# A change to a kernel

A Trainium2 kernel in raw Bass for eight cores. Each change is traced through the code before it is run; then its result is given, and at the end why.

## The inputs

From the reference program:

~~~python
D_MODEL = 1024
BATCH = 1
SEQ = 1024
DEPTH = 1
MEM_LEN = 256
MIX_WIDTH = D_MODEL
SGU_WIDTH = MIX_WIDTH // 2
SGU_GROUPS = 4
SGU_GROUP_DIM = SGU_WIDTH // SGU_GROUPS
CHUNK = 128
SB_WIDTH = MIX_WIDTH - SGU_WIDTH
SB_HEAD_DIM = 64
SB_HEADS = SB_WIDTH // SB_HEAD_DIM
Q_BLOCK = 128
XA_HEADS = 4
XA_HEAD_DIM = D_MODEL // XA_HEADS
D_FF = ((8 * D_MODEL // 3 + 127) // 128) * 128
IN_COLS = 2 * SGU_WIDTH + 3 * SB_WIDTH
EPS = 1e-6
kernel_name = "hybrid_sgu_stickbreaking_macaron_block"
_drawn_inputs = setup_inputs
def setup_inputs(seed: int = 0) -> dict:
    key = jax.random.key(seed)
    ks = iter(jax.random.split(key, 40))
    L, D, F = DEPTH, D_MODEL, D_FF
    def nrm(shape, scale):
        return jax.random.normal(next(ks), shape, jnp.float32) * scale
    def gain(shape):
        return 1.0 + nrm(shape, 0.02)
    return {
        "x": nrm((BATCH, SEQ, D), 1.0),
        "mem": nrm((BATCH, MEM_LEN, D), 1.0),
        "ffn1_pre_g": gain((L, D)),
        "ffn1_post_g": gain((L, D)),
        "ffn1_w_gate": nrm((L, D, F), D ** -0.5),
        "ffn1_w_up": nrm((L, D, F), D ** -0.5),
        "ffn1_w_down": nrm((L, F, D), F ** -0.5),
        "mix_pre_g": gain((L, D)),
        "mix_post_g": gain((L, D)),
        "w_in": nrm((L, D, IN_COLS), D ** -0.5),
        "sgu_norm_g": gain((L, SGU_GROUPS, SGU_GROUP_DIM)),
        "sgu_norm_b": nrm((L, SGU_GROUPS, SGU_GROUP_DIM), 0.02),
        "sgu_w_s": nrm((L, SGU_GROUPS, CHUNK, CHUNK), CHUNK ** -0.5),
        "sgu_b_s": 1.0 + nrm((L, SGU_GROUPS, CHUNK), 0.02),
        "sgu_out_g": gain((L, SGU_WIDTH)),
        "sb_out_g": gain((L, SB_WIDTH)),
        "w_out": nrm((L, MIX_WIDTH, D), MIX_WIDTH ** -0.5),
        "xa_pre_g": gain((L, D)),
        "xa_post_g": gain((L, D)),
        "mem_norm_g": gain((L, D)),
        "xa_w_q": nrm((L, D, XA_HEADS * XA_HEAD_DIM), D ** -0.5),
        "xa_w_kv": nrm((L, D, 2 * XA_HEADS * XA_HEAD_DIM), D ** -0.5),
        "xa_w_o": nrm((L, XA_HEADS * XA_HEAD_DIM, D), (XA_HEADS * XA_HEAD_DIM) ** -0.5),
        "ffn2_pre_g": gain((L, D)),
        "ffn2_post_g": gain((L, D)),
        "ffn2_w_gate": nrm((L, D, F), D ** -0.5),
        "ffn2_w_up": nrm((L, D, F), D ** -0.5),
        "ffn2_w_down": nrm((L, F, D), F ** -0.5),
        "final_norm_g": gain((L, D)),
    }
def setup_inputs(seed=0):
    import zlib
    import numpy as np
    out = dict(_drawn_inputs(seed))
    spreads = {}
    factors = {'ffn1_pre_g': 3.788,
     'ffn1_post_g': 5.889,
     'mix_pre_g': 3.41,
     'mix_post_g': 4.324,
     'sgu_norm_g': 8.0,
     'sgu_norm_b': 22.224,
     'sgu_b_s': 7.769,
     'sgu_out_g': 6.225,
     'sb_out_g': 5.747,
     'xa_pre_g': 5.025,
     'xa_post_g': 19.06,
     'mem_norm_g': 3.277,
     'ffn2_pre_g': 86.186,
     'ffn2_post_g': 176.425,
     'final_norm_g': 20.539}
    for name, (base, spread) in spreads.items():
        noise = np.random.default_rng([zlib.crc32(name.encode()), seed]).standard_normal(out[name].shape)
        drawn = base * np.exp(spread * noise) if base else spread * noise
        out[name] = __import__('jax').numpy.asarray(drawn.astype(out[name].dtype))
    for name, factor in factors.items():
        out[name] = (out[name] * factor).astype(out[name].dtype)
    return out
~~~

## The kernel

This version passes the check below. Parts that the changes do not touch are left out, as marked.

~~~python
from contextlib import ExitStack
import concourse.bass as bass
from concourse import mybir
ACT = mybir.ActivationFunctionType
ALU = mybir.AluOpType
AX = mybir.AxisListType
F32 = mybir.dt.float32
F32R = mybir.dt.float32r
BF16 = mybir.dt.bfloat16
CORES = 8
P = 128
BANK = 512
EPS = 1e-6
MASKED = -1e30
def build(nc, a, out):
    S, D = a["x"].shape
    M = a["mem"].shape[1]
    FF = a["ffn1_w_gate"].shape[2]
    G, CH = a["sgu_w_s"].shape[1:3]
    SW = a["sgu_out_g"].shape[1]
    GD = SW // G
    SBW = a["sb_out_g"].shape[1]
    HD = 64
    SBH = SBW // HD
    XHEADS = 4
    XHD = D // XHEADS
    NT = S // P
    OWN = NT - 1
    NK = D // P
    NM = M // P
    NF = FF // P
    CHUNKS = NF // 2
    UNITS = 2 * CHUNKS
    PAIRS = NT // 2
    SLOT = 2 * D
    HALF = S // 2
    COLS = 256
    K_GROUPS = 2 * SBW // P
    XK_BLOCKS = D // COLS
    U_COLS, VG_COLS, Q_COLS = 0, SW, 2 * SW
    K_COLS, V_COLS = 2 * SW + SBW, 2 * SW + 2 * SBW
    assert S == D == 1024 and NF % 2 == 0 and CH == P and GD == P and HALF == BANK == SW == SBW and NM == 2
# ... lines 43 to 48 stand in the diff
            return ctx.enter_context(nc.semaphore(name))
        def sems(stage, *names):
            return {n: sem(f"{stage}_{n}") for n in names}
        def sb(name, shape, dt=F32):
            return ctx.enter_context(nc.sbuf_tensor(name, shape, dt))
# ... lines 54 to 72 stand in the diff
        ws_t, = overlay(("ws_t", [P, G, P], F32))
        square_out = sb("square_out", [P, D], BF16)
        probs_t, = overlay(("probs_t", [P, D], F32))
# ... lines 76 to 83 stand in the diff
            ("m_hi", [P, NK, M], F32R), ("m_lo", [P, NK, M], F32R))
        ring_gh, _, ring_i = overlay(("ring_gh", [P, 2, 2, SLOT], F32), ("past_gh", [P, 2 * SLOT], F32),
                                     ("ring_i", [P, 2, SLOT], F32))
        ring_gh_r, _, ring_i_r = overlay(("ring_gh_r", [P, 2, 2, SLOT], F32R), ("past_gh_r", [P, 2 * SLOT], F32R),
# ... lines 88 to 93 stand in the diff
        ring_j, xq_row, xq_t, probs = overlay(
            ("ring_j", [P, 2, SLOT], F32), ("xq_row", [P, D], F32), ("xq_t", [P, NK, P], F32),
            ("probs", [P, XHEADS, M], F32))
        ring_j_r, own_gate, own_hid, own_hid_hi, own_hid_lo = overlay(
            ("ring_j_r", [P, 2, SLOT], F32R), ("own_gate", [P, 2, COLS], F32), ("own_hid", [P, 2, COLS], F32),
            ("own_hid_hi", [P, 2, COLS], F32R), ("own_hid_lo", [P, 2, COLS], F32R))
        y = sb("y", [P, NT, D])
        h_own = y[:, OWN, :]
        v_sb, = overlay(("v_sb", [P, NT, SBW], F32))
        ring_k, = overlay(("ring_k", [P, 2, SLOT], F32))
        ring_k_r, = overlay(("ring_k_r", [P, 2, SLOT], F32R))
        hid_ring, = overlay(("hid_ring", [P, 2, 2, S], F32))
        hid_ring_r = sb("hid_ring_r", [P, 2, 2, S], F32R)
        product_1, sum_2, sum_3 = overlay(("product_1", [P, HALF], F32), ("sum_2", [P, HALF], F32),
                                          ("sum_3", [P, HALF], F32))
        normed = sb("normed", [P, 2, D])
        projected = normed[:, 1, :]
        b12_raw, = overlay(("b12_raw", [P, 2, BANK], F32))
        gain_post = sb("gain_post", [P, D])
        gain_pre = sb("gain_pre", [P, D])
        ps = ctx.enter_context(nc.psum_tensor("ps", [P, 8, BANK], F32))
        def bank(b, n=1):
            return ps[:, b:b + n, :].rearrange("p b c -> p (b c)")
        def turn_bank(t):
            return bank(4 + 2 * (t % 2), 2)
        x_in = a["x"]
        hid_dram = nc.dram_tensor("hid_scratch", [CHUNKS, P, 2, S], F32, kind="Internal").ap()
        RIGHTS = ("b11", "b22", "t1", "t2", "t3", "t4", "b21")
        RIGHT_OF = {1: "b11", 2: "b21", 3: "b22", 4: "t4", 5: "t1", 6: "t2", 7: "t3"}
        SUM_OF = {5: 0, 6: 1, 7: 2, 3: 3}
        BANK_OF = {1: 1, 6: 1, 7: 1, 4: 1, 5: 2, 3: 2, 2: 0}
        GATHER_START = (1, 2, 5)
        products = [(1, 1)]
        for u in range(1, UNITS):
            products += [(u, 2), (u, 6), (u, 5), (u, 7)] + [(u + 1, 1)] * (u + 1 < UNITS) + [(u, 4), (u, 3)]
# ... lines 129 to 138 stand in the diff
                return block_sums[:, SUM_OF[p], :].rearrange("p (k c) -> p k c", c=P)
            k, c = {1: (0, 0), 2: (1, 0), 4: (1, 1)}[p]
            return unit_block(u, c, k)
        def unit_block(u, c, k):
            whole = unit_raw[:, u % 2, :].rearrange("p (k c) -> p k c", c=2 * P)
            return whole[:, k * NK // 2:(k + 1) * NK // 2, c * P:(c + 1) * P]
        def by_tiles(x):
            return x.rearrange("p (k c) -> p k c", c=P)
# ... lines 147 to 153 stand in the diff
        def first_bank(g, t):
            return bank(((2, 6), (2, 3))[g][t])
# ... lines 156 to 162 stand in the diff
        def t_place(p):
            return t_raw[:, (p + 1) % 2]
        FIRST = NT % GROUP
        GROUPS = [list(range(FIRST))] + [list(range(t, t + GROUP)) for t in range(FIRST, NT, GROUP)]
        PLACE = {t: (g, j) for g, tiles in enumerate(GROUPS) for j, t in enumerate(tiles)}
        def down_bank(g, j):
            return 6 - 2 * j if g == 0 else 2 * j
        def value_bank(t):
            return t % 4
        def hid_part(n, part, r=True):
            g = n // CHUNKS
            width = 2 * len(GROUPS[g]) * P
            return (hid_ring_r if r else hid_ring)[:, n % 2, part, 0:width]
        ring_mem = {"A": (ring_a[:, 0, :], ring_a_r[:, 1, :], ring_a_r[:, 0, :]),
                    "I": (ring_i[:, 0, :], ring_i_r[:, 1, :], ring_i_r[:, 0, :]),
                    "J": (ring_j[:, 0, :], ring_j_r[:, 1, :], ring_j_r[:, 0, :]),
                    "K": (ring_k[:, 0, :], ring_k_r[:, 1, :], ring_k_r[:, 0, :])}
        for j, name in enumerate("DEF"):
            ring_mem[name] = (ring_def[:, j, 0, :], ring_def_r[:, j, 1, :], ring_def_r[:, j, 0, :])
        for j, name in enumerate("GH"):
            ring_mem[name] = (ring_gh[:, j, 0, :], ring_gh_r[:, j, 1, :], ring_gh_r[:, j, 0, :])
        def block_cols(name, c0):
            w = a[name][0].rearrange("(k p) c -> p k c", p=P)
            half = NK // 2
            return lambda dst: [(dst.rearrange("p (k c) -> p k c", c=COLS)[:, i * half:(i + 1) * half, :],
                                 w[:, i * half:(i + 1) * half, c0:c0 + COLS]) for i in range(2)]
        def block_rows(name, k0, c0):
            w = a[name][0].rearrange("(k p) c -> p k c", p=P)
            return lambda dst: [(dst.rearrange("p (k c) -> p k c", c=BANK)[:, 2 * i:2 * i + 2, :],
                                 w[:, k0 + 2 * i:k0 + 2 * i + 2, c0:c0 + BANK]) for i in range(2)]
        def block_gate_up(k0, j):
            def parts(dst):
                dst = dst.rearrange("p (k g c) -> p k g c", g=2, c=COLS)
                return [(dst[:, :, i, :], a[f"ffn2_w_{n}"][0].rearrange("(k p) c -> p k c", p=P)
                         [:, k0:k0 + 4, j * COLS:(j + 1) * COLS]) for i, n in enumerate(("gate", "up"))]
            return parts
        def block_down(j):
            w = a["ffn2_w_down"][0].rearrange("(f p) c -> p f c", p=P)
            return lambda dst: [(dst[:, f * D:(f + 1) * D], w[:, 2 * j + f, :]) for f in range(2)]
        def block_first_down(i):
            w = a["ffn1_w_down"][0].rearrange("(f p) c -> p f c", p=P)
            return lambda dst: [(dst[:, f * D:(f + 1) * D], w[:, 2 * i + f, :]) for f in range(2)]
        stream = []
        def put(*blocks):
            stream.extend(blocks)
            return len(stream) - len(blocks)
        def both_halves(name, c0):
            return [block_rows(name, 4 * s, c0) for s in range(2)]
        N_FIRST_DOWN = put(*[block_first_down(i) for _ in GROUPS for i in range(CHUNKS)])
        N_V = put(*both_halves("w_in", V_COLS))
        N_K = put(*[block_cols("w_in", K_COLS + b * COLS) for b in range(SBW // COLS)])
        N_Q = put(*both_halves("w_in", Q_COLS))
        N_VG = put(*both_halves("w_in", VG_COLS))
        N_U = put(*both_halves("w_in", U_COLS))
        N_MK = [put(block_cols("xa_w_kv", 0)), put(block_cols("xa_w_kv", COLS))]
        N_MV = [put(*both_halves("xa_w_kv", D))]
        N_WO = put(*both_halves("w_out", 0), *both_halves("w_out", BANK))
        N_MK += [put(block_cols("xa_w_kv", b * COLS)) for b in range(2, XK_BLOCKS)]
        N_XQ = put(*both_halves("xa_w_q", 0), *both_halves("xa_w_q", BANK))
        N_MV.append(put(*both_halves("xa_w_kv", D + BANK)))
        N_XO = put(*both_halves("xa_w_o", 0), *both_halves("xa_w_o", BANK))
        N_GU = [put(block_gate_up(0, 0), block_gate_up(4, 0))]
        N_DOWN = []
        for j in range(CHUNKS):
            if j + 1 < CHUNKS:
                N_GU.append(put(block_gate_up(0, j + 1), block_gate_up(4, j + 1)))
            N_DOWN.append(put(block_down(j)))
        POOL_EARLY = [N_MK[1], N_MV[0], N_MV[0] + 1]
        POOL_LATE = N_DOWN[1:-1]
        POOL_SPLITS = POOL_EARLY + POOL_LATE
        places = list(("DGFEH" + "DAFE" * N_V)[:N_V] + "DA" + "FEDA" * 3 + "FEGHJK" + "DAFEGHJKDA"
                      + "FEGHIJKDA" * len(stream))
        places = places[:len(stream)]
        PREVIOUS = [max((m for m in range(n) if places[m] == places[n]), default=None) for n in range(len(stream))]
        USE = [places[:n].count(places[n]) for n in range(len(stream))]
        def ring_raw(n):
            return ring_mem[places[n]][0]
        def ring_hi(n):
            return ring_mem[places[n]][1]
        def ring_lo(n):
# ... lines 243 to 255 left out
        norm0 = sems("norm0", *PRE, "turned", "b_hi", "b_lo", "b12", "t_raw", "t_hi", "t_lo", "t_last")
# ... lines 257 to 264 left out
        mem_full = sem("mem_full")
        ffn = sems("ffn", "first_hi", "first_lo", "first", "left_hi", "left_lo", "sums", "product", "p1", "u2", "u3", "c11",
                   "c22", "c12", "gate", "hid", "stored", "hid_hi", "hid_lo", "down")
        mix = sems("mix", "v", "v_done", "k", "k_done", "q_done", "vg", "u", "bn", "stats", "rstd", "centred", "gained",
                   "vn", "mixed", "out_a", "const", "ws_raw", "masked", "ws_turned", "ws", "padded", "q_turned", "q_full")
        sb_att = sems("sb", "z", "beta", "keep", "suffix", "attn", "turned", "attn_t", "av")
        xkv = sems("xkv", "k", "k_done", "v", "v_done")
        xatt = sems("xatt", "q_done", "q_turned", "q_full", "logits", "max", "neg", "probs", "recip", "scaled", "turned",
                    "probs_t", "o", "o_hi", "o_full")
        out_rows = [sem(f"out_rows{cb}") for cb in range(2)]
        ffn2 = sems("ffn2", "half", "gate", "hid", "turned", "hid_hi", "hid_full")
        stored_out = sem("stored_out")
        block = ctx.enter_context(nc.Block())
        def last_tile_done(t):
            g, _ = PLACE[t]
            if t == GROUPS[g][-1]:
                return ring_used, (g + 1) * CHUNKS
            return ffn["down"], t - g + 1
        def value_done(t):
            return (ring_used, N_V + 2) if t == OWN else (mix["v"], t + 1)
        EARLY_KEYS = 4
        def mem_key_bank(j):
            return 7 if j < EARLY_KEYS else 6 + j % 2
        def mem_value_bank(cb, t):
            return (7, 3)[t] if cb == 0 else t
        @block.sync
        def _(sp):
            def x_tile_load(n):
                if n >= 4:
                    sp.wait_ge(norm0["normed"], n - 3)
                t = X_ORDER[n]
                sp.dma_start(x_rows[:, n % 4, :], x_in[t * P:(t + 1) * P, :]).then_inc(x_tile[n % 4], 16)
            def unit_load(u):
                if u == 2:
                    sp.wait_ge(ffn["first"], len(FIRST_PARTS))
                elif u > 2:
                    sp.wait_ge(ffn["left_lo"], NUMBER[u - 2, 4] + 1)
                    sp.wait_ge(ffn["sums"], 4 * (u - 2))
                w = a[f"ffn1_w_{('gate', 'up')[u % 2]}"][0].rearrange("(k p) c -> p k c", p=P)
                dst = unit_raw[:, u % 2, :].rearrange("p (k c) -> p k c", c=2 * P)
                for i in range(2):
                    k = slice(i * NK // 2, (i + 1) * NK // 2)
                    sp.dma_start(dst[:, k, :], w[:, k, u // 2 * 2 * P:(u // 2 + 1) * 2 * P]).then_inc(unit_full[u % 2], 16)
            def hid_store(i):
                sp.wait_ge(ffn["hid"], 4 * (i + 1))
                sp.dma_start(hid_dram[i], hid_out[:, :, :]).then_inc(ffn["stored"], 16)
            x_tile_load(0)
            sp.dma_start(gain_pre[:, :], a["ffn1_pre_g"].broadcast_to((P, D))).then_inc(norm0["gains"], 16)
            for n in range(1, 4):
                x_tile_load(n)
            unit_load(0)
            for n in range(4, NT):
                x_tile_load(n)
            unit_load(1)
            sp.dma_start(sgu_bc[:, 0, :], a["sgu_norm_g"][0].rearrange("(o g) d -> o (g d)", o=1)
                         .broadcast_to((P, SW))).then_inc(mix["const"], 16)
            sp.dma_start(sgu_bc[:, 1, :], a["sgu_norm_b"][0].rearrange("(o g) d -> o (g d)", o=1)
                         .broadcast_to((P, SW))).then_inc(mix["const"], 16)
            sp.dma_start(small[:, 0:G], a["sgu_b_s"][0].rearrange("g t -> t g"),
                         allow_slow_non_contiguous=True).then_inc(mix["const"], 16)
            for u in range(2, UNITS):
                unit_load(u)
                if u % 2 == 1:
                    hid_store(u // 2 - 1)
            def ring_load(n):
                if PREVIOUS[n] is not None:
                    sp.wait_ge(ring_used, PREVIOUS[n] + 1)
                for dst, src in stream[n](ring_raw(n)):
                    sp.dma_start(dst, src).then_inc(ring_full[places[n]], 16)
            def hid_load(n):
                g, i = divmod(n, CHUNKS)
                tiles = GROUPS[g]
                if n >= 2:
                    sp.wait_ge(ring_used, n - 1)
                src = hid_dram[i][:, :, tiles[0] * P:(tiles[-1] + 1) * P]
                sp.dma_start(hid_part(n, 0, False).rearrange("p (f t) -> p f t", f=2), src).then_inc(hid_full[n % 2], 16)
            sp.wait_ge(ffn["left_lo"], NUMBER[UNITS - 1, 4] + 1)
            sp.wait_ge(ffn["sums"], 4 * (UNITS - 1))
            ring_load(0)
            sp.wait_ge(ffn["product"], NUMBER[UNITS - 1, 2] + 1)
# ... lines 345 to 353 stand in the diff
            ring_load(5)
            hid_load(3)
            hid_store(CHUNKS - 1)
            hid_load(4)
            sp.wait_ge(ffn["stored"], 16 * CHUNKS)
            ring_load(6)
            for n in range(5, N_V):
                hid_load(n)
                ring_load(n + 2)
            first_g = places.index("G", N_K)
            ring_load(N_K)
            sp.wait_ge(norm1["normed"], NT - 1)
            sp.dma_start(ws_raw[:, :, :], a["sgu_w_s"][0].rearrange("g t s -> t g s")).then_inc(mix["ws_raw"], 16)
            sp.wait_ge(norm1["h"], NT)
            sp.dma_start(resid_a[:, :, :], a["mem"][0].rearrange("(t p) d -> p t d", p=P)).then_inc(mem_full, 16)
            for n in range(N_K + 1, first_g):
                ring_load(n)
            sp.wait_ge(sb_att["av"], SBH)
            for n in range(first_g, len(stream)):
                if n == places.index("I"):
                    sp.wait_ge(ring_used, N_MV[1] + 2)
                ring_load(n)
            for cb in range(2):
                at = slice(cb * BANK, (cb + 1) * BANK)
                sp.wait_ge(out_rows[cb], 1)
                sp.dma_start(out[:, at], projected[:, at]).then_inc(stored_out, 16)
            sp.wait_ge(stored_out, 32)
        CONSTANT_STEPS = 7
        own_steps = [CONSTANT_STEPS]
        def after(pool, op):
            own_steps[0] += 1
            op.then_inc(own_result, 1)
            pool.wait_ge(own_result, own_steps[0])
        def rstd_y(pool, s, t, width=D, n=None):
            pool.wait_ge(s["sum_y"], (t if n is None else n) + 1)
            after(pool, pool.tensor_scalar(sums[:, t:t + 1], sums[:, t:t + 1], 1.0 / width, EPS, ALU.mult, ALU.add))
            pool.tensor_tensor(rstd[:, t:t + 1], sums[:, t:t + 1], half_pow[:, 0:1], ALU.pow).then_inc(s["rstd_y"], 1)
        def rstd_h(pool, s, t, width=D, n=None):
            col = slice(NT + t, NT + t + 1)
            pool.wait_ge(s["sum_h"], (t if n is None else n) + 1)
            after(pool, pool.tensor_scalar(sums[:, col], sums[:, col], 1.0 / width, EPS, ALU.mult, ALU.add))
            pool.tensor_tensor(rstd[:, col], sums[:, col], half_pow[:, 0:1], ALU.pow).then_inc(s["rstd_h"], 1)
        @block.gpsimd
        def _(pool):
            pool.memset(half_pow[:, :], -0.5).then_inc(own_result, 1)
            pool.memset(ident[:, :], 0.0).then_inc(own_result, 1)
            pool.memset(ident_bf[:, :], 0.0).then_inc(own_result, 1)
            pool.memset(causal_neg[:, :], 0.0).then_inc(own_result, 1)
            pool.wait_ge(own_result, 4)
            for m in (ident, ident_bf):
                pool.affine_select(out=m[:, :], in_=m[:, :], compare_op=ALU.not_equal, fill=1.0, base=0,
                                   pattern=[[-1, P]], channel_multiplier=1).then_inc(own_result, 1)
            pool.affine_select(out=causal_neg[:, :], in_=causal_neg[:, :], compare_op=ALU.is_gt, fill=MASKED,
                               base=0, pattern=[[-1, P]], channel_multiplier=1).then_inc(own_result, 1)
            def block_sum(u, m):
                a11, a12, a21, a22 = (unit_block(u, c, k) for c in range(2) for k in range(2))
                s1, s2, s3, s4 = (by_tiles(block_sums[:, n, :]) for n in range(4))
                dst, x, z, op = ((s1, a21, a22, ALU.add), (s2, s1, a11, ALU.subtract),
                                 (s3, a11, a21, ALU.subtract), (s4, a12, s2, ALU.subtract))[m]
                if m == 0:
                    pool.wait_ge(unit_full[u % 2], 32 * (u // 2 + 1))
                if u > 1:
                    pool.wait_ge(ffn["left_lo"], NUMBER[u - 1, (5, 6, 7, 3)[m]] + 1)
                if m in (1, 3):
                    pool.wait_ge(ffn["sums"], 4 * (u - 1) + m)
                pool.tensor_tensor(dst, x, z, op).then_inc(ffn["sums"], 1)
            def x_sums(p):
                at = slice(p * P, (p + 1) * P)
                for m, name in enumerate(("t1", "t2", "t3", "t4")):
                    pool.wait_ge(norm0["t_hi"], 4 * p + m + 1)
                    pool.tensor_tensor(right(name, 1)[:, :, at], by_tiles(t_place(p)[:, m, :]),
                                       right(name, 0)[:, :, at].bitcast(F32), ALU.subtract).then_inc(norm0["t_lo"], 1)
            for n in range(4):
                rstd_h(pool, norm0, n)
            for b in range(2):
                pool.wait_ge(ffn["first_hi"], b + 1)
                pool.tensor_tensor(by_tiles(first_left(b, 1)), unit_block(0, b // 2, b % 2),
                                   by_tiles(first_left(b, 0).bitcast(F32)), ALU.subtract).then_inc(ffn["first_lo"], 1)
            for p in range(PAIRS - 1):
                for n in range(2 * p + 4, min(2 * p + 6, NT)):
# ... lines 434 to 458 left out
            pool.tensor_tensor(var, var, half_pow[:, 0:G], ALU.pow).then_inc(mix["rstd"], 1)
# ... lines 460 to 466 left out
            def own_rstd(k, col, summed, done):
# ... lines 468 to 472 left out
                pool.tensor_tensor(rstd[:, col:col + 1], both, half_pow[:, 0:1], ALU.pow).then_inc(own_norm[done], 1)
# ... lines 474 to 482 left out
        def _(act):
# ... lines 484 to 501 left out
            def x_square(n):
                act.wait_ge(x_tile[n % 4], 16 * (n // 4 + 1))
                square_sum(x_rows[:, n % 4, :], NT + n, norm0["sum_h"], n + 1)
            def x_blocks(p):
# ... lines 506 to 511 left out
                if p >= 2:
                    act.wait_ge(norm0["b_lo"], blocks_done(1))
                    act.wait_ge(norm0["t_raw"], 4 * (p - 1))
# ... lines 515 to 517 left out
                if p % 2:
# ... lines 519 to 523 left out
                    act.activation(b12_pairs(b12_split[:, 0]), b12_raw_pairs, ACT.Copy).then_inc(norm0["b_hi"], 1)
            def x_sums(p):
                at = slice(p * P, (p + 1) * P)
                for m, name in enumerate(("t1", "t2", "t3", "t4")):
                    act.wait_ge(norm0["t_raw"], 4 * p + m + 1)
                    act.activation(right(name, 0)[:, :, at], by_tiles(t_place(p)[:, m, :]), ACT.Copy)\
                       .then_inc(norm0["t_hi"], 1)
            def first_gate(part):
                g, t = FIRST_PARTS[part]
                act.wait_ge(ffn["first"], part + 1)
                act.activation(gate_act[:, :, g * 2 * P:(g + 1) * 2 * P].rearrange("p (c t) x -> p t c x", t=2)[:, t],
                               first_bank(g, t).rearrange("p (c x) -> p c x", c=2), ACT.Silu).then_inc(ffn["gate"], 1)
            def next_left_hi(q):
                u, p = products[q]
                if q >= LEFTS:
                    act.wait_ge(ffn["product"], q - LEFTS + 1)
                elif left_slot(q) == LEFTS // 2:
# ... lines 541 to 569 left out
            def gate_in_place(c, i, quarter):
                act.wait_ge(ffn[c], 2 * i)
                act.activation(gate_act[:, quarter, :], gate_act[:, quarter, :], ACT.Silu).then_inc(ffn["gate"], 1)
# ... lines 573 to 581 left out
            for q, (u, p) in enumerate(products):
                act.wait_ge(ffn["product"], q + 1)
# ... lines 584 to 595 left out
                if q + AHEAD < len(products):
                    next_left_hi(q + AHEAD)
                i = u // 2
                if u % 2 == 0:
                    if p == 6:
                        gate_in_place("c11", i, 0)
                    if p == 4:
                        gate_in_place("c22", i, 3)
                        act.wait_ge(ffn["hid"], 4 * i - 1)
                        act.activation(gate_act[:, 2, :], unit_bank(u, p), ACT.Silu).then_inc(ffn["gate"], 1)
                    if p == 3:
                        gate_in_place("c12", i, 1)
                if q == len(products) - 4:
                    next_hi(0)
                elif q == len(products) - 3:
# ... lines 611 to 613 left out
                elif q == len(products) - 2:
# ... lines 615 to 631 left out
            for n in range(N_V):
# ... lines 633 to 644 left out
                if n == 4:
                    act.wait_ge(ffn["left_lo"], len(products))
# ... lines 647 to 673 left out
            for idx in range(K_GROUPS):
# ... lines 675 to 677 left out
                act.activation(k_t[:, idx // 2, h * HALF:(h + 1) * HALF], bank(idx % 4), ACT.Copy).then_inc(mix["k_done"], 1)
# ... lines 679 to 733 left out
            def mem_values(cb, t):
                act.wait_ge(*((ring_used, N_MV[cb] + 2) if t else (xkv["v"], cb + 1)))
                act.activation(mem_v[:, t, cb * BANK:(cb + 1) * BANK], bank(mem_value_bank(cb, t)), ACT.Copy)\
                   .then_inc(xkv["v_done"], 1)
            def half_hi(s, n):
                cb = n % 2
                act.wait_ge(s["turned"], n + 1)
                act.activation(act_hi[:, cb * NK // 2:(cb + 1) * NK // 2, :],
                               bank(4 + cb).rearrange("p (k c) -> p k c", c=P), ACT.Copy).then_inc(s["x_hi"], 1)
            def own_square_y(k, cb, sem, done):
                act.wait_ge(sem, done)
                square_sum(bank(cb), Y_COL + 2 * k + cb, own_norm["sum_y"], 2 * k + cb + 1, BANK)
            def own_square_h(k, cb):
                act.wait_ge(own_norm["h"], 2 * k + cb + 1)
                square_sum(h_own[:, cb * BANK:(cb + 1) * BANK], H_COL + 2 * k + cb, own_norm["sum_h"], 2 * k + cb + 1, BANK)
# ... lines 749 to 774 left out
            for cb in range(2):
                act.wait_ge(ring_used, N_XQ + 2 * cb + 2)
                act.activation(xq_row[:, cb * BANK:(cb + 1) * BANK], bank(2 + cb), ACT.Copy, scale=rstd_n)\
# ... lines 778 to 788 left out
            for cb in range(2):
                act.wait_ge(xatt["o"], cb + 1)
                act.activation(act_hi[:, cb * NK // 2:(cb + 1) * NK // 2, :],
# ... lines 792 to 828 left out
            act.activation(projected[:, BANK:D], normed[:, 0, BANK:D], ACT.Copy,
                           scale=rstd[:, H_COL + 2 * NORM4:H_COL + 2 * NORM4 + 1]).then_inc(out_rows[1], 1)
        @block.vector
        def _(dve):
# ... lines 833 to 846 left out
            def x_normed(n):
# ... lines 848 to 850 left out
                dve.scalar_tensor_tensor(normed[:, n % 2, :], x_rows[:, n % 4, :], rstd[:, NT + n:NT + n + 1],
# ... lines 852 to 857 left out
            def x_sums(p):
# ... lines 859 to 864 left out
                dve.tensor_tensor(t1, b12_raw[:, p % 2, :], b11, ALU.subtract).then_inc(norm0["t_raw"], 1)
                dve.wait_ge(norm0["t_raw"], 4 * p + 1)
                dve.tensor_tensor(t2, b22, t1, ALU.subtract).then_inc(norm0["t_raw"], 1)
                dve.tensor_tensor(t3, b22, b12_raw[:, p % 2, :], ALU.subtract).then_inc(norm0["t_raw"], 1)
                dve.wait_ge(norm0["t_raw"], 4 * p + 2)
                dve.tensor_tensor(t4, b21, t2, ALU.subtract).then_inc(norm0["t_raw"], 1)
# ... lines 871 to 873 left out
            def x_lo_odd(p):
                x_lo_block(p, "b22", 2, X_BANKS[2 * p + 1][1])
                if p % 2:
                    dve.wait_ge(norm0["b_hi"], blocks_done(p))
                    dve.tensor_tensor(b12_pairs(b12_split[:, 1]), b12_raw_pairs, b12_pairs(b12_split[:, 0]).bitcast(F32),
# ... lines 879 to 920 left out
            QUARTER = {2: (0, "c11", product_1, "p1"), 7: (3, "c22", sum_3, "u3"), 3: (1, "c12", sum_2, "u2")}
            HID_ORDER = {2: 0, 7: 1, 4: 2, 3: 3}
            for q, (u, p) in enumerate(products):
                i, is_up = divmod(u, 2)
                if p in HID_ORDER:
                    quarter = QUARTER[p][0] if p in QUARTER else 2
                    c, t = divmod(quarter, 2)
                    hid = hid_out[:, c, t * HALF:(t + 1) * HALF]
                    gate = gate_act[:, quarter, :]
# ... lines 930 to 933 left out
                    dve.wait_ge(ffn["product"], q + 1)
                if p in QUARTER:
                    _, done, part, part_done = QUARTER[p]
                    dve.wait_ge(ffn[part_done], u)
                    total = unit_bank(u, 5 if p == 7 else p)
                    dve.tensor_tensor(hid if is_up else gate, part[:, :], total, ALU.add).then_inc(ffn[done], 1)
# ... lines 940 to 946 left out
                if q + AHEAD < len(products):
                    next_left_lo(q + AHEAD)
                if len(products) - 3 <= q < len(products) - 1:
                    next_lo(q - len(products) + 3)
                    hid_lo(q - len(products) + 3)
# ... lines 952 to 1058 left out
            def half_lo(s, n):
                cb = n % 2
                at = slice(cb * NK // 2, (cb + 1) * NK // 2)
# ... lines 1062 to 1064 left out
            def own_scaled(k, cb, weight):
                at = slice(cb * BANK, (cb + 1) * BANK)
# ... lines 1067 to 1071 left out
            def own_residual(k):
# ... lines 1073 to 1082 left out
                halves = [(cb, slice(cb * BANK, (cb + 1) * BANK)) for cb in range(2)]
# ... lines 1084 to 1105 left out
            half = NK // 2
# ... lines 1107 to 1127 left out
            for cb in range(2):
                at = slice(cb * BANK, (cb + 1) * BANK)
# ... lines 1130 to 1170 left out
            dve.tensor_scalar(projected[:, 0:BANK], normed[:, 0, 0:BANK],
# ... lines 1172 to 1176 left out
        def turn(pe, s, t):
            pe.wait_ge(s["normed"], t + 1)
            for k in range(NK):
                mm = pe.transpose(turn_bank(t)[:, k * P:(k + 1) * P], normed[:, t % 2, k * P:(k + 1) * P], ident[:, :])
            mm.then_inc(s["turned"], 1)
        def rows_part(pe, b, src_hi, src_lo, s, w_hi_, w_lo_, at):
            for k in range(4):
                kk = 4 * s + k
                mm = split3(pe, bank(b), src_hi[:, kk, at], src_lo[:, kk, at], w_hi_[:, k * BANK:(k + 1) * BANK],
                            w_lo_[:, k * BANK:(k + 1) * BANK], s == 0 and k == 0, s == 1 and k == 3)
            return mm
        def cols_group(pe, dst, n, c, src_hi, src_lo, at):
            for k in range(NK):
                w = slice(k * COLS + c * P, k * COLS + (c + 1) * P)
                mm = split3(pe, dst, ring_hi(n)[:, w], ring_lo(n)[:, w], src_hi[:, k, at], src_lo[:, k, at],
                            k == 0, k == NK - 1)
            return mm
        @block.tensor
        def _(pe):
            pe.wait_ge(own_result, CONSTANT_STEPS)
            def turn_x(n):
                pe.wait_ge(norm0["normed"], n + 1)
                if n in (4, 5, 6):
                    pe.wait_ge(norm0["t_raw"], (4, 8, 8)[n - 4])
# ... lines 1201 to 1204 left out
                for k in range(NK):
                    h, c = divmod(k, NK // 2)
# ... lines 1207 to 1209 left out
            def first_unit(part):
                g, t = FIRST_PARTS[part]
# ... lines 1212 to 1220 left out
                for c in range(2):
                    for kk in range(NK):
                        h, k = divmod(kk, NK // 2)
                        if (h, t) == (0, 1):
                            rh, rl = (b12_split[:, part, k, :] for part in range(2))
                        else:
                            rh, rl = (right(f"b{h + 1}{t + 1}", part)[:, k, at] for part in range(2))
                        lh, ll = (first_left(2 * c + h, part)[:, k * P:(k + 1) * P] for part in range(2))
                        mm = split3(pe, first_bank(g, t)[:, c * 2 * P:(c + 1) * 2 * P], lh, ll, rh, rl, kk == 0, kk == NK - 1)
# ... lines 1230 to 1240 left out
            pe.wait_ge(norm0["t_raw"], 4 * PAIRS)
            for q, (u, p) in enumerate(products):
# ... lines 1243 to 1263 left out
                for k in range(NK // 2):
                    at = slice(k * P, (k + 1) * P)
                    mm = split3(pe, unit_bank(u, p), left_hi(q)[:, at], left_lo(q)[:, at], right(RIGHT_OF[p], 0)[:, k, :],
                                right(RIGHT_OF[p], 1)[:, k, :], p in GATHER_START and k == 0,
                                k == NK // 2 - 1, p != 2)
                mm.then_inc(ffn["product"], 1)
            def split_ready(n):
                pe.wait_ge(*split_done(n))
            def turn_norm1(t):
# ... lines 1273 to 1275 left out
                for k in range(NK):
# ... lines 1277 to 1279 left out
            for n in range(N_V):
# ... lines 1281 to 1285 left out
                for j, t in enumerate(tiles):
# ... lines 1287 to 1291 left out
                    for h in range(2):
                        for f in range(2):
                            at = slice(f * D + h * BANK, f * D + (h + 1) * BANK)
# ... lines 1295 to 1319 left out
            for idx in range(K_GROUPS):
# ... lines 1321 to 1328 left out
                mm = cols_group(pe, bank(idx % 4), N_K + b, n // 2, x_hi, x_lo, slice(h * HALF, (h + 1) * HALF))
# ... lines 1330 to 1356 left out
            def scores(n):
# ... lines 1358 to 1367 left out
                for c in range(0, S, BANK):
                    pe.matmul(z[:, c:c + BANK], q[:, n // 2, :], k_t[:, n // 2, c:c + BANK], start=True, stop=c + BANK < S)
# ... lines 1370 to 1427 left out
            def turn_half(s, n):
                cb = n % 2
                pe.wait_ge(s["normed"], n + 1)
                for k in range(NK // 2):
                    at = slice(cb * BANK + k * P, cb * BANK + (k + 1) * P)
# ... lines 1433 to 1451 left out
            for cb in range(2):
                pe.wait_ge(xatt["q_done"], cb + 1)
                for k in range(BANK // P):
                    at = slice(cb * BANK + k * P, cb * BANK + (k + 1) * P)
                    mm = pe.transpose(bank(4 + cb)[:, k * P:(k + 1) * P], xq_row[:, at], ident[:, :])
                mm.then_inc(xatt["q_turned"], 1)
            pe.wait_ge(xkv["k_done"], NK)
            for cb in range(2):
                pe.wait_ge(xatt["q_full"], cb + 1)
                for h in (2 * cb, 2 * cb + 1):
                    for c in range(2):
                        mm = pe.matmul(bank(6, 2)[:, h * M:(h + 1) * M], xq_t[:, 2 * h + c, :], mem_k[:, 2 * h + c, :],
                                       start=c == 0, stop=c == 1)
                mm.then_inc(xatt["logits"], 1)
            pe.wait_ge(own_norm["scaled"], 2 * NORM2 + 2)
            mem_values(1, 0)
            for cb in range(2):
                for h in (2 * cb, 2 * cb + 1):
                    pe.wait_ge(xatt["scaled"], h + 1)
                    for m in range(NM):
                        at = slice((h % 2 * NM + m) * P, (h % 2 * NM + m + 1) * P)
                        mm = pe.transpose(bank(4 + cb)[:, at], probs[:, h, m * P:(m + 1) * P], ident[:, :])
                mm.then_inc(xatt["turned"], 1)
            mem_values(1, 1)
            for cb in range(2):
                pe.wait_ge(xatt["probs_t"], cb + 1)
                pe.wait_ge(xkv["v_done"], NM * (cb + 1))
                for k in range(cb * NK // 2, (cb + 1) * NK // 2):
                    h = k // (NK // XHEADS)
                    for m in range(NM):
                        mm = pe.matmul(bank(2, 2)[:, k * P:(k + 1) * P], mem_v[:, m, k * P:(k + 1) * P],
                                       probs_t[:, (h * NM + m) * P:(h * NM + m + 1) * P], start=m == 0, stop=m == NM - 1)
                mm.then_inc(xatt["o"], 1)
            for cb in range(2):
                own_rows(cb, N_XO + 2 * cb, act_hi, act_lo, whole, xatt["o_full"])
            turn_half(own_norm, 2 * NORM3)
            turn_half(own_norm, 2 * NORM3 + 1)
            def own_gate_up(j, s):
                n = N_GU[j] + s
                split_ready(n)
                if j == 0:
                    pe.wait_ge(own_norm["x_full"], 2 * NORM3 + s + 1)
                if s == 0 and j >= 2:
                    pe.wait_ge(ffn2["hid"], j - 1)
                rows_part(pe, 2 + j % 2, act_hi, act_lo, s, ring_hi(n), ring_lo(n), whole).then_inc(ring_used, 1)
            def own_down(j, halves=(0, 1)):
                n = N_DOWN[j]
                split_ready(n)
                pe.wait_ge(ffn2["hid_full"], j + 1)
                for cb in halves:
                    for f in range(2):
                        at = slice(f * D + cb * BANK, f * D + (cb + 1) * BANK)
                        tokens = slice(f * P, (f + 1) * P)
                        mm = split3(pe, bank(cb), own_hid_hi[:, j % 2, tokens], own_hid_lo[:, j % 2, tokens],
                                    ring_hi(n)[:, at], ring_lo(n)[:, at], j == 0 and f == 0, j == CHUNKS - 1 and f == 1)
                    if cb == 0 and j == CHUNKS - 1:
                        mm.then_inc(ffn2["half"], 1)
                if cb == 1:
                    mm.then_inc(ring_used, 1)
            def turn_hidden(j):
                pe.wait_ge(ffn2["hid"], j + 1)
                if j >= 2:
                    pe.wait_ge(ffn2["hid_full"], j - 1)
                for f in range(2):
                    at = slice(f * P, (f + 1) * P)
                    mm = pe.transpose(bank(4 + j % 2)[:, at], own_hid[:, j % 2, at], ident[:, :])
                mm.then_inc(ffn2["turned"], 1)
            for s in range(2):
                own_gate_up(0, s)
            for j in range(CHUNKS - 1):
                own_gate_up(j + 1, 0)
                turn_hidden(j)
                own_gate_up(j + 1, 1)
                if j + 2 < CHUNKS:
                    own_down(j)
            own_down(CHUNKS - 2, (0,))
            turn_hidden(CHUNKS - 1)
            own_down(CHUNKS - 2, (1,))
            own_down(CHUNKS - 1)
_INS = ["x", "mem", "ffn1_pre_g", "ffn1_post_g", "ffn1_w_gate", "ffn1_w_up", "ffn1_w_down", "mix_pre_g",
        "mix_post_g", "w_in", "sgu_norm_g", "sgu_norm_b", "sgu_w_s", "sgu_b_s", "sgu_out_g", "sb_out_g", "w_out",
        "xa_pre_g", "xa_post_g", "mem_norm_g", "xa_w_q", "xa_w_kv", "xa_w_o", "ffn2_pre_g", "ffn2_post_g",
        "ffn2_w_gate", "ffn2_w_up", "ffn2_w_down", "final_norm_g"]
def kernel(**inputs):
    import numpy as _np
# ... lines 1537 to 1543 stand in the diff
        if name == "x":
            v = v[0]
        arrays[f"in_{name}"] = v
        args[name] = nc.dram_tensor(f"in_{name}", v.shape, _mybir.dt.from_np(v.dtype), kind="ExternalInput").ap()
    tokens, width = arrays["in_x"].shape
    rows = tokens // CORES
    out = nc.dram_tensor("out_0", (rows, width), _mybir.dt.float32, kind="ExternalOutput").ap()
    build(nc, args, out)
    in_maps = []
    for c in range(CORES):
        seen = (c + 1) * rows
        x = _np.zeros((tokens, width), arrays["in_x"].dtype)
        x[tokens - seen:] = arrays["in_x"][:seen]
        in_maps.append({**arrays, "in_x": x})
    r = _run(nc, in_maps, core_ids=list(range(CORES)))
    return _np.concatenate([r.results[c]["out_0"] for c in range(CORES)], axis=0)[None]
~~~

## The check

Each version is built for the chip and then run in the instruction-level simulator with its race detector on. The run must end, and the outputs must be finite and agree with the reference within bounds. A version can fail by a data race, a semaphore race, a deadlock, NaN or inf, wrong values, a read of memory that it has not written, or a refusal by the build. The simulator fills memory that was never written with NaN and refuses most reads of bytes that still belong to an earlier tile.

## Change 1, to the kernel above

~~~diff
--- before.py
+++ after.py
@@ -43,6 +43,10 @@
     own = slice(OWN * P, S)
     LEFTS, AHEAD = 8, 5
     GROUP = 3
+    RIGHT_STEP = ((0, 4, 8, 12, 2, 6, 10), (0, 4, 8, 12, 14, 16, 24))
+    LEFT_STEP = ((0, 2, 4, 6, 8, 10, 12, 14), (0, 4, 8, 12, 2, 6, 16, 24))
+    LINE = 16
+    RIGHT_PAD, LEFT_PAD = 14 * 2 * LINE, 2 * LEFTS * 2 * LINE
     ctx = ExitStack()
     with ctx:
         def sem(name):
@@ -54,19 +58,19 @@
         def overlay(*tensors):
             with ExitStack() as place:
                 return [place.enter_context(nc.sbuf_tensor(n, shape, dt)) for n, shape, dt in tensors]
-        half_pow = sb("half_pow", [P, 8])
         unit_raw, left_ring, gate_act, hid_out, block_sums = overlay(
-            ("unit_raw", [P, 2, SLOT], F32), ("left_ring", [P, LEFTS, 2, BANK], F32R), ("gate_act", [P, 4, HALF], F32),
+            ("unit_raw", [P, 2, SLOT], F32), ("left_ring", [P, 2 * LEFTS * BANK + LEFT_PAD], F32R), ("gate_act", [P, 4, HALF], F32),
             ("hid_out", [P, 2, S], F32), ("block_sums", [P, 4, BANK], F32))
-        b12_split, _, x_rows, _, _, t_raw = overlay(
+        b12_split, _, x_rows, _, _, _, t_raw = overlay(
             ("b12_split", [P, 2, NK // 2, 2 * P], F32R), ("past_b12", [P, SLOT], F32), ("x_rows", [P, 4, D], F32),
-            ("at_f", [P, 2, SLOT], F32), ("at_gate", [P, 4, HALF], F32), ("t_raw", [P, 2, 4, BANK], F32))
+            ("at_f", [P, 2, SLOT], F32), ("past_left", [P, LEFT_PAD], F32), ("at_gate", [P, 4, HALF], F32), ("t_raw", [P, 2, 4, BANK], F32))
         ring_def, ring_a, resid_a = overlay(
             ("ring_def", [P, 3, 2, SLOT], F32), ("ring_a", [P, 2, SLOT], F32), ("resid_a", [P, 2, D], F32))
         _, mem_v = overlay(("at_mem_v", [P, 4, 2, SLOT], F32), ("mem_v", [P, NM, D], F32))
         ring_def_r = sb("ring_def_r", [P, 3, 2, SLOT], F32R)
         ring_a_r = sb("ring_a_r", [P, 2, SLOT], F32R)
         at_resid = sb("at_resid", [P, SLOT])
+        sb("past_resid", [P, LEFT_PAD])
         ident = sb("ident", [P, P])
         ident_bf = sb("ident_bf", [P, P], BF16)
         causal_neg = sb("causal_neg", [P, P], BF16)
@@ -76,8 +80,9 @@
         sgu_bc = sb("sgu_bc", [P, 2, SW])
         sums = sb("sums", [P, 4 * NT])
         rstd = sb("rstd", [P, 4 * NT])
+        half_pow = sb("half_pow", [P, 8])
         small = sb("small", [P, 96])
-        rights, = overlay(("rights", [P, 7, 2, NK // 2, HALF], F32R))
+        rights, = overlay(("rights", [P, 14 * SLOT + RIGHT_PAD], F32R))
         beta, keep, suffix, attn_t, mem_k, act_hi, act_lo, m_hi, m_lo = overlay(
             ("beta", [P, 3, S], F32), ("keep", [P, 2, S], F32), ("suffix", [P, S], F32), ("attn_t", [P, 2, S], F32),
             ("mem_k", [P, NK, M], F32), ("act_hi", [P, NK, P], F32R), ("act_lo", [P, NK, P], F32R),
@@ -88,6 +93,7 @@
                                          ("ring_i_r", [P, 2, SLOT], F32R))
         x_hi = sb("x_hi", [P, NK, S], F32R)
         x_lo = sb("x_lo", [P, NK, S], F32R)
+        sb("past_x", [P, RIGHT_PAD])
         k_t, u_row, vg_row, q_row, q_even, q_odd, ws_raw = overlay(
             ("k_t", [P, SBW // P, S], F32), ("u_row", [P, SW], F32), ("vg_row", [P, SW], F32), ("q_row", [P, SBW], F32),
             ("q_even", [P, SBW // P, P], F32), ("q_odd", [P, SBW // P, P], F32), ("ws_raw", [P, G, P], F32))
@@ -129,10 +135,13 @@
         NUMBER = {p: q for q, p in enumerate(products)}
         def left_slot(q):
             return (q + LEFTS // 2 - len(products)) % LEFTS
+        def left_place(slot, part):
+            at = (2 * slot + part) * (BANK + 2 * LINE) + LEFT_STEP[part][slot]
+            return left_ring[:, at:at + BANK]
         def left_hi(q):
-            return left_ring[:, left_slot(q), 0, :]
+            return left_place(left_slot(q), 0)
         def left_lo(q):
-            return left_ring[:, left_slot(q), 1, :]
+            return left_place(left_slot(q), 1)
         def left_raw(q):
             u, p = products[q]
             if p in SUM_OF:
@@ -147,7 +156,9 @@
         def unit_bank(u, p):
             return bank(3 * ((u + 1) % 2) + BANK_OF[p])
         def right(name, part):
-            return rights[:, RIGHTS.index(name), part, :, :]
+            n = RIGHTS.index(name)
+            at = (2 * n + part) * (SLOT + 2 * LINE) + RIGHT_STEP[part][n]
+            return rights[:, at:at + SLOT].rearrange("p (k c) -> p k c", c=HALF)
         X_ORDER = [t for p in range(PAIRS) for t in (p, p + PAIRS)]
         X_BANKS = ((0, 1), (2, 3), (4, 5), (6, 7), (0, 1), (3, 7), (4, 5), (3, 6))
         FIRST_PARTS = [(g, t) for g in range(PAIRS // 2) for t in ((1, 0) if g == 0 else (0, 1))]
@@ -156,7 +167,7 @@
         def blocks_done(p):
             return 3 * (p + 1) + (p + 1) // 2
         def first_left(b, part):
-            return left_ring[:, LEFTS // 2 + b, part, :]
+            return left_place(LEFTS // 2 + b, part)
         def b12_pairs(x):
             return x.rearrange("p k (j c) -> p j k c", c=P)
         b12_raw_pairs = b12_raw[:, :, :].rearrange("p j (k c) -> p j k c", c=P)
@@ -345,9 +356,8 @@
             hid_load(0)
             hid_load(1)
             ring_load(1)
-            sp.wait_ge(ffn["product"], len(products) - LEFTS // 2)
+            sp.wait_ge(ffn["product"], len(products))
             ring_load(2)
-            sp.wait_ge(ffn["product"], len(products))
             ring_load(3)
             ring_load(4)
             hid_load(2)
@@ -1537,7 +1547,7 @@
     import concourse.bacc as _bacc
     from concourse import mybir as _mybir
     from concourse.bass_utils import run_bass_kernel_spmd as _run
-    nc = _bacc.Bacc("TRN2", target_bir_lowering=False, num_devices=CORES)
+    nc = _bacc.Bacc("TRN2", target_bir_lowering=False, num_devices=CORES, dynamic_dma_scratch_size=8192)
     arrays, args = {}, {}
     for name in _INS:
         v = _np.ascontiguousarray(inputs[name])
~~~

### Trace

1. The hunks in order.
 - New constants: `LINE = 16`, two step tables, `RIGHT_PAD` = 14·2·16 = 448 words, `LEFT_PAD` = 2·8·2·16 = 512 words.
 - `half_pow` leaves the head of SBUF. `left_ring` becomes flat with 512 extra words. `past_left` enters the `x_rows` overlay, and `past_resid` follows `at_resid`.
 - `half_pow` returns after `rstd`. `rights` becomes flat with 448 extra words.
 - `past_x` is placed after `x_lo`.
 - `left_hi`, `left_lo` and `first_left` go through `left_place`; `right` computes a flat offset.
 - The wait before `ring_load(2)` rises from `len(products) - LEFTS // 2` to `len(products)`.
 - `dynamic_dma_scratch_size=8192` is added.

2. Do the left slots fit and stay apart? The pitch is BANK + 2·LINE = 544 words, and a place begins at (2·slot+part)·544 plus a step. The largest step is 24, and 24 + 512 = 536 is below 544. First place: words 0 to 512. Middle, slot 4 part 0: 4352 + 8 = 4360 to 4872. Last, slot 7 part 1: 15·544 + 24 = 8184 to 8696, against 8192 + 512 = 8704. They are disjoint and in bounds, and both step rows have eight entries.

3. The rights: the pitch is 2048 + 32 = 2080 words. `b11` part 0 is 0 to 2048. `t3` part 0 begins at 8·2080 + 2 = 16642. The last, `b21` part 1, is 13·2080 + 24 = 27064 to 29112, inside 28672 + 448 = 29120. The largest step, 24, is below 32. Each place is 2048 contiguous words, so `rearrange("p (k c) -> p k c", c=HALF)` gives [128, 4, 512] as before. Every step is a whole number of 4-byte elements, which meets the operand-start rule the Trainium skill gives under SBUF. The partition dimension is untouched.

4. The first overlay region, in KiB: `unit_raw` 0–16, `left_ring` 16–50, `gate_act` 50–58, `hid_out` 58–66, `block_sums` 66–74. The second overlay: `b12_split` 0–8, `past_b12` 8–16, `x_rows` 16–32, `at_f` 32–48, `past_left` 48–50, `at_gate` 50–58, `t_raw` 58–74. Seven names unpack seven tensors. `t_raw` still lies exactly on `hid_out` and `block_sums`. The persistent tensors `ring_def_r` 0–48, `ring_a_r` 48–64, `at_resid` 64–72 and `past_resid` 72–74 cover the region, so `ident` starts clear at 74.

5. Can `first_left` strike `x_rows`? It uses slots 4 to 7, starting at least 17408 bytes into `left_ring`; `x_rows` ends at 16384. Slot 3 part 1 ends at (3808 + 12 + 512)·4 = 17328 bytes, before slot 4. The early left products still have the first-half slots on `x_rows`, as their waits expect.

6. Ring F occupies 32–48 KiB, ring E 16–32. Four products remain after `len(products) - 4`, and `left_slot` puts them in slots 0 to 3. Slot 3 now runs to 16384 + 17328 = 33712 bytes, which enters F's raw half at 32768. Would the load of F overwrite a live left? The changed line `sp.wait_ge(ffn["product"], len(products))` now precedes `ring_load(2)`, so all 147 products have completed. E and A follow it. D at 0–16 touches only `unit_raw`, whose waits did not move.

7. Does the stronger wait make a cycle? `ring_load(0)`, `hid_load(0)`, `hid_load(1)` and `ring_load(1)` are issued before it, and the printed DVE tail calls only `next_lo(0)`, `next_lo(1)`, `hid_lo(0)` and `hid_lo(1)` inside the product loop. The tensor queue's last products use lefts prepared five ahead. Nothing printed makes product 147 depend on block 2. `ring_load(3)` already stood behind the same count.

8. Ring A, 48–64 KiB, now covers the tail of slot 7, `gate_act` and most of `hid_out`. `ring_load(6)` is the first A load, and `sp.wait_ge(ffn["stored"], 16 * CHUNKS)` stands before it. All eleven stores have then read `hid_out`, and the final store itself waited `ffn["hid"]` at 44.

9. `resid_a` stays at 64–72 but now shares 64–66 with the end of `hid_out`; formerly it met `block_sums` and not `hid_out`. Can an early write to it pass the last store? The printed `mem` load comes after `norm1["h"]` on the same sync stream that waited for `stored`. Another writer may be on the scalar engine near `if n == 4: act.wait_ge(ffn["left_lo"], len(products))`; those lines are left out. `left_lo` alone does not order the store. If that iteration first splits block n + 2 = 6, its ring load is behind `stored`; this is not printed. The point stays open.

10. The rights region, from base R in bytes: `x_hi` 0–32768, `x_lo` to 65536, `past_x` to 67328, `y` to 100096, `hid_ring_r` to 116480. `rights` is 29120·4 = 116480, an exact fit. `hid_load(0)` comes after only `NUMBER[UNITS - 1, 2] + 1` products, with `t4` still needed. Does `hid_ring` touch `t4`? `t4` part 1 ends at (11·2080 + 16 + 2048)·4 = 99776, below 100096. `hid_ring` meets only `b21`, whose last reader is that very product.

11. G is also loaded there: bytes 0–16384, raw and high. `b11` spans 0 to 16512, and `b22` starts at (4160 + 4)·4 = 16656. Product (21, 1) precedes (21, 2) in `products`, so `b11` is dead. H, 16384–32768, meets `b22`, and `ring_load(4)` waits for all products. `y` meets `t3`, `t4` and the first 216 bytes of `b21`; `b21` dies earlier than `t4`, so this adds no later reader.

12. Later overlays `k_t`, `ring_j` and their companions sit at the base of `y`, so they move with it; 28 KiB of them still end at `h_own`. `product_1` moves with `normed`. `half_pow` is still written by the Pool memset, under the same name, before its reads.

13. Space: 75776 + 512 + 256 + 256 + 2048 + 4096 + 128 + 128 + 32 + 384 = 83616 = R. Adding 65536 + 1792 + 32768 + 16384 + 8192 + 4096 + 4096 gives 216480. The SBUF figure of 229376 less 16384 would be about 208 KiB, too small; less 8192 it is about 216 KiB. The old sum was 212640. The smaller scratch matters only to DMAs issued from Pool, and none is printed.

14. No certain fault appears. The riskiest new neighbour on the printed lines is F over slot 3, closed by the raised `ffn["product"]` wait; `hid_ring` against `t4` closes by 320 bytes. The remaining risk is a data race on `resid_a` against the last hidden store. The forecast is that the version passes.

Verdict before the run: it passes the check (chance of passing: 75 in 100).

### Result

The version passed the check. It also gave the right result on a Trainium2 chip.

## Why change 1 passed

A near version failed with a data race:

~~~text
RaceCondition: Single-core race (core 0)
WRITE(t_raw) without proper synchronization with prior op WRITE(square_out) which is Activation instruction #19, but this WRITE is only synchronized with Activation instructions through #17.
Prior Instruction I-1033 : ACT Activation wait:S[norm0_sum_h]>=5 out=[dt.bfloat16@square_out_set:[[1024, 128], [1, 1024]], dt.float32@sums_set+13:[[32, 128], [1, 1]]] in=[dt.float32@x_rows_set+1024:[[4096, 128], [1, 1024]], 0, 1, 0] func=ActivationFunctionType.Square  update:S[norm0_sum_h]++1
[cut]
~~~

From that version to this one:

~~~diff
--- before.py
+++ after.py
@@ -71,4 +71,5 @@
         ring_a_r = sb("ring_a_r", [P, 2, SLOT], F32R)
         at_resid = sb("at_resid", [P, SLOT])
+        sb("past_resid", [P, LEFT_PAD])
         ident = sb("ident", [P, P])
         ident_bf = sb("ident_bf", [P, P], BF16)
@@ -356,7 +357,6 @@
             hid_load(1)
             ring_load(1)
-            sp.wait_ge(ffn["product"], len(products) - LEFTS // 2)
+            sp.wait_ge(ffn["product"], len(products))
             ring_load(2)
-            sp.wait_ge(ffn["product"], len(products))
             ring_load(3)
             ring_load(4)
~~~

The widened `left_ring` pushes the end of `t_raw` from 72 to 74 KiB, since `past_left` adds `LEFT_PAD` = 512 words, or 2048 bytes. An overlay gives its space back, so only the persistent tensors after it hold that range. `sb("past_resid", [P, LEFT_PAD])` adds exactly those bytes and starts `ident` at 74 KiB. The rule comes from the code, in `overlay` and the allocation order.

The near version lacks that line. There `ident` starts at 72 KiB and `square_out` covers 73 to 75, so `t_raw` meets its first 1 KiB. The message names this pair: WRITE(t_raw) against the Square that writes `square_out` and `sums_set+13`, row n = 5. The writer is likely the `t4` subtraction, whose second place is 72 to 74. `ident`, `ident_bf` and `causal_neg` lay under it too. In the kernel before the change, `t_raw` ended where `at_resid` ends.

The other differing line guards a second overlap. Slot 3 now ends at byte 33712, past ring F's start at 32768. With only `len(products) - LEFTS // 2` awaited, the load of F could meet the last product's left, slot 3. That race was not run by itself.

The trace in hindsight. The forecast was right. Step 4 decided it: "`past_resid` 72–74 cover the region, so `ident` starts clear at 74". That is the line whose absence gave the near version's race. Step 6 correctly closes the other difference. Step 14 ranks F over slot 3 as riskiest; the message instead shows the tensors after `at_resid`. The sums recount: 147 products, 99776, 116480 and 216480 bytes. Step 9 rested on left-out lines and a guess about the split at n = 4; the pass shows no race on `resid_a` in the simulator, and the chip gave the right result. Step 5's appeal to waits also rested partly on left-out lines.

To carry over. When a tensor inside a released overlay grows, recompute where each overlay ends and check that the persistent tensors following it reserve the whole range. Then recheck each load whose wait assumed the old slot boundaries.
